# A change to a kernel

A Trainium2 kernel in raw Bass. Each change is traced through the code before it is run; then its result is given, and at the end why.

## The inputs

From the reference program:

~~~python
D_MODEL = 1024
BATCH = 1
SEQ = 256
DEPTH = 2
N_HEADS = 16
HEAD_DIM = 64
ATTN_DIM = N_HEADS * HEAD_DIM
ROT_DIM = HEAD_DIM // 4
ROPE_THETA = 500000.0
D_FF = 2816
FFN_RESIDUAL_WEIGHT = 0.5
N_A_LAYERS = DEPTH // 2
N_B_LAYERS = DEPTH - N_A_LAYERS
DILATION_PAIRS = ((128, 1), (512, 4), (2048, 16))
MOBA_BLOCK = 256
MOBA_TOPK = 3
MOBA_Q_CHUNK = 32
RMS_EPS = 1e-6
N_HEADS_2 = D_MODEL // HEAD_DIM
N_A = max(1, DEPTH // 2)
N_B = DEPTH - N_A
DECAY_LORA = 64
AAA_LORA = 64
MV_LORA = 32
GATE_LORA = 160
N_GROUPS = 4
EXP_PER_GROUP = 8
N_EXPERTS = N_GROUPS * EXP_PER_GROUP
TOP_K = 2
D_EXPERT = 512
EXPERT_BLOCK = 128
Q_BLOCK = 128
DEEPNORM_ALPHA = (2 * DEPTH) ** 0.25
DEEPNORM_BETA = (8 * DEPTH) ** -0.25
LN_EPS = 1e-5
GN_EPS = 64e-5
QK_EPS = 1e-6
_drawn_inputs = setup_inputs
def setup_inputs(seed=0):
    out = dict(first_inputs(seed))
    for name, value in second_inputs(seed + 1).items():
        if name != "x":
            out[name + "_2"] = value
    return out
def setup_inputs(seed=0):
    import zlib
    import numpy as np
    out = dict(_drawn_inputs(seed))
    spreads = {}
    factors = {'ffn1_norm': 2.936,
     'mix_norm': 4.013,
     'ffn2_norm': 3.53,
     'kv_norm': 5.969,
     'ada_b_2': 3.335,
     'rw_w1_2': 8.0,
     'rw_w2_2': 8.0,
     'rw_a0_2': 3.789,
     'rw_a1_2': 4.847,
     'rw_a2_2': 4.551,
     'rw_kk_2': 7.821,
     'rw_ka_2': 4.831,
     'rw_gn_g_2': 7.006,
     'rw_gn_b_2': 5.946,
     'kv_ada_w_2': 4.991,
     'kv_ada_b_2': 8.0,
     'kv_knorm_2': 8.0,
     'fx_qnorm_2': 8.0,
     'moe_bgrp_2': 5.873,
     'moe_bexp_2': 8.0}
    for name, (base, spread) in spreads.items():
        noise = np.random.default_rng([zlib.crc32(name.encode()), seed]).standard_normal(out[name].shape)
        drawn = base * np.exp(spread * noise) if base else spread * noise
        out[name] = __import__('jax').numpy.asarray(drawn.astype(out[name].dtype))
    for name, factor in factors.items():
        out[name] = (out[name] * factor).astype(out[name].dtype)
    return out
~~~

## The kernel

This version passes the check below. Parts that the changes do not touch are left out, as marked.

~~~python
from contextlib import ExitStack, contextmanager
import numpy as np
import concourse.bass as bass
from concourse import mybir
F32 = mybir.dt.float32
I32 = mybir.dt.int32
U32 = mybir.dt.uint32
ALU = mybir.AluOpType
ACT = mybir.ActivationFunctionType
AX = mybir.AxisListType
P = 128
SEQ, D = 256, 1024
TB = SEQ // P
KC = D // P
H, HD = 16, 64
# ... lines 16 to 21 left out
BANK = 512
# ... lines 23 to 25 left out
GN_EPS = 64e-5
QK_EPS = 1e-6
ALPHA = float((2 * 2) ** 0.25)
DECAY = float(np.exp(-0.5))
ROT = HD // 4
HALF = ROT // 2
THETA = 500000.0
DILATIONS = ((128, 1), (512, 4), (2048, 16))
CH = 64
# ... lines 35 to 49 left out
    row, col = p[:, None], p[None, :]
# ... lines 51 to 90 left out
    def take(self, dmas=1):
        slot = self.pos % R
        self.lots[slot] += 16 * dmas
        self.pos += 1
        if self.i is None:
            return slot, self.lots[slot], self.pos
        return slot, self.i * (16 * self.per // R) + self.lots[slot], self.i * self.per + self.pos
# ... lines 98 to 106 left out
PROJ = [("qkv_a", 6, "act"), ("wo_a", 2, "dve"), ("kv_b", 4, "act"), ("q_b", 2, "act"), ("wo_b", 2, "dve"),
# ... lines 108 to 110 left out
PROJ_AT, PROJ_TAKES, PROJ_DONE, _b = {}, [], [], 0
_taken, _sums = {"act": 0, "dve": 0}, 0
for _name, _k, _eng in PROJ:
    PROJ_AT[_name] = _b
    _b += _k
    for _ in range(_k):
        PROJ_DONE.append(_sums)
        _sums += TB
# ... lines 119 to 125 stand in the diff
NROW = 6
PAIRS = N_EXP // 2
PROJ_N = {n: k for n, k, _ in PROJ}
# ... lines 129 to 134 stand in the diff
    ctx = ExitStack()
    with ctx:
        def sb(name, shape, dt=F32):
            return ctx.enter_context(nc.sbuf_tensor(name, shape, dt))
        def sem(name):
            return ctx.enter_context(nc.semaphore(name))
        ring = sb("ring", [P, R, UNIT])
        X = sb("X", [P, TB, D])
        xt = sb("xt", [P, KC, SEQ])
        const = sb("const", [P, NCONST])
        gains = sb("gains", [P, len(GAINS) * KC])
        B = [sb(f"B{i}", [P, TB, D]) for i in range(10)]
# ... lines 147 to 157 left out
        bank = [ctx.enter_context(nc.psum_tensor(f"bank{i}", [P, BANK], F32)) for i in range(8)]
        Xn = B[0]
        Q, K, V = B[1], B[2], B[3]
        QT = B[4][:].rearrange("p a (b c) -> p (a b) c", c=SEQ)
        KT = B[5][:].rearrange("p a (b c) -> p (a b) c", c=SEQ)
# ... lines 163 to 165 left out
        ff_h_t = [work[:, 1, 256 * i:256 * (i + 1)] for i in range(4)]
# ... lines 167 to 178 left out
        rR, rK, rV, rG, rA, rS, rKK = B[1], B[2], B[3], B[4], B[5], B[6], B[0]
# ... lines 180 to 183 left out
        AR = fm(B[6]).rearrange("p r (x t) -> p r x t", x=2)
# ... lines 185 to 189 left out
        rk_t = [_tiles[0:9], _tiles[9:18]]
        rk_n = [_tiles[18][:, 0:256], _tiles[18][:, 256:512]]
# ... lines 192 to 194 left out
        def tiny(i, n):
            return small_s[:, i:i + n]
        small_s = sb("small_s", [P, 256])
        cs = tiny(100, KC)
        hs_sum, hs_root, hs_inv, bonus = [tiny(112 + 32 * i, 32) for i in range(4)]
        rms_m, rms_r, rms_i = [[tiny(6 * i + 2 * j, 2) for i in range(2)] for j in range(3)]
        at_max, at_bias, at_sum, at_inv = [[tiny(16 + 8 * i + 2 * j, 2) for i in range(3)] for j in range(4)]
        rows = sb("rows", [P, NROW, D])
        bc = [rows[:, i, :] for i in range(NROW)]
# ... lines 204 to 232 left out
        fQ, fK, fV, fG, fGT = B[1], B[2], B[3], B[0], fm(B[9])
# ... lines 234 to 238 left out
        fx_b, fx_kn, fx_qn = fx[:, 0, 864:880], fx[:, 0, 880:944], fx[:, 0, 944:1008]
# ... lines 240 to 243 left out
        for name in TRANS:
            tr_source.setdefault(name, Xn)
# ... lines 246 to 251 stand in the diff
        mod_chain = sem("mod_chain")
# ... lines 253 to 263 left out
        tr_src = sem("tr_src")
# ... lines 265 to 269 left out
        pj_dve = sem("pj_dve")
        ff_gu = sem("ff_gu")
        ff_silu = sem("ff_silu")
        ff_h = sem("ff_h")
        ff_down = sem("ff_down")
        ff_out = sem("ff_out")
# ... lines 276 to 288 left out
        rk_z = sem("rk_z")
        rk_f = sem("rk_f")
# ... lines 291 to 301 left out
        rk_pe = [sem(f"rk_pe{i}") for i in range(2)]
# ... lines 303 to 335 left out
        fx_z1 = sem("fx_z1")
# ... lines 337 to 342 stand in the diff
        done = sem("done")
# ... lines 344 to 346 left out
        def rk_wait(eng, who, g, name):
            s, names = {"pe": (rk_pe, RK_PE), "dve": (rk_dve, RK_DVE), "act": (rk_act, RK_ACT)}[who]
            eng.wait_ge(s[g % 2], (g // 2) * len(names) + names.index(name) + 1)
        def rk_heads(g):
            return [(2 * par + pp, par, pp, 2 * (g % 4) + pp, 2 * (2 * (g % 4) + pp) + par)
                    for par in range(2) for pp in range(2)]
# ... lines 353 to 364 left out
            def link(self, ins):
                self.n += 1
                ins.then_inc(self.s, 1)
                self.eng.wait_ge(self.s, self.n)
# ... lines 369 to 371 left out
        def wait_taken(eng, b):
            who, n = PROJ_TAKES[b]
            eng.wait_ge(pj_act if who == "act" else pj_dve, n)
# ... lines 375 to 384 stand in the diff
                for c0, src in parts:
                    n = int(np.prod(src.shape[1:]))
                    dst = ring[0:src.shape[0], slot, c0:c0 + n]
                    if len(src.shape) == 3:
                        dst = dst.rearrange("p (a b) -> p a b", a=src.shape[1])
                    sp.dma_start(dst, src).then_inc(w_landed[slot], 16)
# ... lines 391 to 409 left out
            def finish():
                sp.wait_ge(x_final, 1)
                sp.dma_start(out.rearrange("(h p) d -> p h d", p=P), X[:]).then_inc(done, 16)
                sp.wait_ge(done, 16)
            ffn_n(0)
            panels(A["a_w_qkv"][0], 6)
            panels(A["a_w_o"][0], 2)
            ffn_n(1)
            panels(A["kv_w"], 4)
            ffn_n(2)
            panels(A["b_w_q"][0], 2)
            panels(A["b_w_o"][0], 2)
            ffn_n(3)
            for i in range(3):
                panels(A["rw_rkv_2"][0, i], 2)
            load((0, A["rw_w1_2"][0].rearrange("(k p) n -> p k n", p=P)),
                 (512, A["rw_a1_2"][0].rearrange("(k p) n -> p k n", p=P)), (1024, A["rw_w2_2"][0]))
            load((0, A["rw_g1_2"][0].rearrange("(k p) n -> p k n", p=P)))
            load((0, A["rw_a2_2"][0]), (1024, A["rw_g2_2"][0][0:P]))
            load((0, A["rw_g2_2"][0][P:P + 32]))
            panels(A["rw_wo_2"][0], 2)
            def moe(l):
                g = A["moe_wgate_2"][l].rearrange("(i e) (u k p) n -> i e u p k n", e=2, u=2, p=P)
                u = A["moe_wup_2"][l].rearrange("(i e) (u k p) n -> i e u p k n", e=2, u=2, p=P)
                d = A["moe_wdown_2"][l].rearrange("(i e) (u c p) n -> i e u p c n", e=2, u=2, p=P)
                with cur.loop(sp, PAIRS, 12) as i:
# ... lines 436 to 440 left out
                with overflowed(sp, l):
                    with sp.Fori(0, N_EXP) as i:
                        sp.wait_ge(ov_step[l], i + 1)
                        for j in range(3):
                            for half in range(2):
                                dst = ring[:, 2 * j + half, :]
                                src = w[j][i, :, half]
                                sp.dma_start(dst.rearrange("p (k n) -> p k n", k=src.shape[1]), src)\
                                    .then_inc(ov_landed[l], 16)
                    sp.wait_ge(ov_step[l], N_EXP + 1)
            moe(0)
            panels(A["kv_w_2"], 4)
            panels(A["fx_wqg_2"][0], 4)
            panels(A["fx_wo_2"][0], 2)
            moe(1)
            finish()
        @block.tensor
        def _(pe):
            cur = Cursor()
            owed = [0]
            pe.sem_inc(w_free, R)
# ... lines 462 to 465 left out
            def mm(out, lhsT, rhs, start=True, stop=True, signal=None, transpose=False, tile=None):
                if transpose:
                    ins = pe.transpose(out, lhsT, rhs)
                else:
                    ins = pe.matmul(out, lhsT, rhs, start=start, stop=stop, skip_group_check=True)
                if signal is not None:
                    ins.then_inc(signal, 1)
                elif owed[0]:
                    ins.then_inc(w_free, owed[0])
                    owed[0] = 0
            def mod_sums(r):
# ... lines 477 to 481 left out
                for b in range(4):
                    mm(bank[4 + b][0:1, :], cst("upto", TB, SEQ)[:, 0, SEQ - 1:SEQ], mod_acc[r % 2][:, b * BANK:(b + 1) * BANK],
                       signal=mod_pe)
            def transposes(name):
                n = TRANS_AT[name]
# ... lines 487 to 492 stand in the diff
                        pe.wait_ge(mod_take, 4 * MODS.index(name) + b + 1)
                    elif n:
                        pe.wait_ge(tr_act if b < 2 else tr_dve, 2 * (n - 1) + b % 2 + 1)
                    for k in (2 * b, 2 * b + 1):
                        for h in range(TB):
                            c = (k % 2) * SEQ + h * P
                            mm(bank[4 + b][:, c:c + P], src[:, h, k * P:(k + 1) * P], ident, transpose=True,
                               signal=tr_pe if k % 2 and h else None)
            def transposed(name):
                pe.wait_ge(tr_act, 2 * TRANS_AT[name] + 2)
                pe.wait_ge(tr_dve, 2 * TRANS_AT[name] + 2)
            def project(name, lhs, halves=TB):
                first = PROJ_AT[name]
                for b in range(first, first + PROJ_N[name]):
                    if b >= 2:
                        wait_taken(pe, b - 2)
                    for u in range(2):
                        s = unit()
                        w = ring[:, s, :].rearrange("p (k n) -> p k n", k=4)
                        for h in range(halves):
                            for k in range(4):
                                kk = 4 * u + k
                                mm(bank[2 * (b % 2) + h][:, :], lhs(kk, h), w[:, k, :], kk == 0, kk == KC - 1,
                                   signal=None if k < 3 or (u == 0 and h < halves - 1) else pj_pe if u else w_free)
                    owed[0] += 1
            def tokens_of(buf):
                return lambda k, h: buf[:, k, h * P:(h + 1) * P]
            def gate_up(q0, i=None):
# ... lines 521 to 523 left out
                for c in range(2):
                    q = q0 + c
                    if q >= 4:
                        pe.wait_ge(ff_h, q - 3 if i is None else i * 4 + (q - 3))
                    for w, o in ((wg, 0), (wu, SEQ)):
                        for k in range(KC):
# ... lines 530 to 532 left out
                            mm(bank[4 + q % 4][:, o:o + SEQ], w[:, k, c * P:(c + 1) * P], xt[:, k, :],
                               k == 0, k == KC - 1, signal=sig)
                owed[0] += 1
# ... lines 536 to 551 stand in the diff
                q = 2 * NSLAB * n
# ... lines 553 to 757 left out
            def rk_transposes(t):
# ... lines 759 to 763 left out
                for x, (s0, s1) in enumerate(((rKK, rR), (rA, rK))):
                    if t == 0:
                        pe.wait_ge(lg_act, 4)
                    for b in range(4):
                        for r in (2 * b, 2 * b + 1):
                            for y, src in enumerate((s0, s1)):
                                c = (r % 2) * SEQ + y * P
                                mm(bank[4 * x + b][:, c:c + P], src[:, t, r * P:(r + 1) * P], ident, transpose=True,
                                   signal=wt_pe if r % 2 and y else None)
                pe.wait_ge(wt_act, 4 * t + 4)
                pe.wait_ge(wt_dve, 4 * t + 4)
            def rk_bank(g, x):
                return bank[4 * (g % 2) + x]
            def four(g, x, lhs, rhs, sig):
                for i in range(4):
# ... lines 779 to 784 stand in the diff
                if act:
# ... lines 786 to 797 left out
            def s_k(g):
                need(g, dve="de")
                for i, par, pp, r, h in rk_heads(g):
                    q = slice(HD * par, HD * par + HD)
                    mm(rk_bank(g, par)[:, pp * SEQ:(pp + 1) * SEQ], BK[q, r, 1, :],
# ... lines 803 to 813 stand in the diff
            def s_d4(g):
# ... lines 815 to 841 left out
                four(g, 1, 7, 4, True)
# ... lines 843 to 851 stand in the diff
                       signal=rk_pe[g % 2] if i == 3 else None)
# ... lines 853 to 866 left out
            def s_z(c):
                def step(g):
                    need(g, f"u_{c}")
                    t = slice(CH * c, CH * c + CH)
                    for i, par, pp, r, h in rk_heads(g):
                        o = rk_bank(g, 2)[HD * par:HD * par + HD, pp * HD:(pp + 1) * HD]
                        hc = slice(h * HD, (h + 1) * HD)
                        mm(o, rA[t, g // 4, hc], rk_t[g % 2][5][t, i * HD:(i + 1) * HD], True, False)
                        mm(o, rK[t, g // 4, hc], rV[t, g // 4, hc], False, True,
# ... lines 876 to 887 stand in the diff
            project("qkv_a", tokens_of(xt))
            transposes("q_a")
            transposes("k_a")
            transposed("k_a")
            wait_taken(pe, PROJ_AT["qkv_a"] + 5)
# ... lines 893 to 906 left out
            attention(1, QT, KT, V)
            attended(1)
            project("wo_b", tokens_of(OT))
            ffn(3)
            transposes("mix_r")
            transposed("mix_r")
            for n, name in enumerate(("rwkv_r", "rwkv_k", "rwkv_v")):
                pe.wait_ge(xi_set, n + 1)
                project(name, tokens_of(xi[n % 2]))
            s3, s4 = low_rank()
            pe.wait_ge(rk_f, 1)
            wait_taken(pe, PROJ_AT["lora_a"] + 1)
            for h in range(TB):
                for j in range(2):
                    mm(bank[2 * h + j][:, :], cst("decay_upto"), rS[:, h, j * BANK:(j + 1) * BANK],
                       signal=rk_c if h and j else None)
# ... lines 923 to 943 left out
            transposes("y_r")
            transposed("y_r")
            project("wo_r", tokens_of(xt))
            moe(0)
            pe.wait_ge(mo_acc, 4 * PAIRS)
            transposes("kv_f")
            transposed("kv_f")
            project("kv_f", tokens_of(xt))
            b = PROJ_AT["forget"]
            wait_taken(pe, b - 2)
            pe.wait_ge(fx_landed, 64)
            for h in range(TB):
# ... lines 956 to 969 stand in the diff
            attention(2, QT, KT, fV, bias=True)
            attended(2)
            project("wo_f", tokens_of(OT))
            moe(1)
        @block.scalar
        def _(act):
            def transposes(name, dst, gain_name=None):
                n = TRANS_AT[name]
                for b in range(2):
                    act.wait_ge(tr_pe, 4 * n + b + 1)
                    if gain_name:
                        for k in (2 * b, 2 * b + 1):
                            ins = act.activation(dst[:, k, :], bank[4 + b][:, (k % 2) * SEQ:(k % 2 + 1) * SEQ],
                                                 ACT.Copy, scale=gain(gain_name, k))
                    else:
                        ins = act.activation(dst[:, 2 * b:2 * b + 2, :], pair_of(bank[4 + b]), ACT.Copy)
                    ins.then_inc(tr_act, 1)
# ... lines 987 to 995 left out
# ... lines 996 to 1004 stand in the diff
            def columns(*bufs):
                return lambda j, h: bufs[j // 2][:, h, (j % 2) * BANK:(j % 2 + 1) * BANK]
            def silu(q, i=None):
                for c in range(2):
                    n = q + c
                    act.wait_ge(ff_gu, n + 1 if i is None else i * 4 + (n + 1))
                    if n >= 2:
                        act.wait_ge(ff_h, n - 1 if i is None else i * 4 + (n - 1))
# ... lines 1013 to 1039 left out
            def moe(l):
# ... lines 1041 to 1074 left out
                with overflowed(act, l):
                    act.wait_ge(ov_step[l], 1)
                    with act.Fori(0, N_EXP) as i:
                        for t in range(TB):
                            act.wait_ge(ov_gu[l], i * 2 + (t + 1))
                            act.activation(ov_h[t], bank[2 * t][:, :], ACT.Silu).then_inc(ov_silu[l], 1)
# ... lines 1081 to 1087 stand in the diff
            ffn(0)
            mod_row(0)
            root(1)
            transposes("mix_a", xt, "mix_0")
            take("qkv_a", columns(Q, K, V))
# ... lines 1093 to 1116 left out
            transposes("ffn3", xt, "ffn2_1")
            ffn(3)
            mod_row(6)
            root(7)
            transposes("mix_r", xt)
            take("rwkv_r", columns(rR))
            take("rwkv_k", columns(rK))
            take("rwkv_v", columns(rV))
            for n, (o, i, f) in enumerate(((lo[0:64, 0:SEQ], bank[4][0:64, 0:SEQ], ACT.Tanh),
                                           (lo[0:64, SEQ:2 * SEQ], bank[5][0:64, 0:SEQ], ACT.Copy),
# ... lines 1127 to 1130 left out
            act.wait_ge(rk_z, 1)
            act.activation(rS[:], rS[:], ACT.Sigmoid).then_inc(rk_f, 1)
# ... lines 1133 to 1168 left out
            for duo in range(4):
                if duo % 2 == 0:
                    for b in range(4):
                        act.wait_ge(wt_pe, 8 * (duo // 2) + b + 1)
                        act.activation(AR[:, 2 * b:2 * b + 2, :, :].rearrange("p r x t -> p (r x t)"), bank[b][:, :],
                                       ACT.Copy).then_inc(wt_act, 1)
# ... lines 1175 to 1179 left out
            n = quarter(3)[2]
            act.activation(hs_root[:, n:n + 8], hs_sum[:, n:n + 8], ACT.Sqrt).then_inc(gn_root, 1)
            transposes("y_r", xt)
            root(8)
            moe(0)
# ... lines 1185 to 1203 stand in the diff
            root(10)
            moe(1)
            root(11)
        @block.vector
        def _(dve):
            ch = Chain(dve, dve_chain)
            link = ch.link
            def row(name):
                n = ROWS.index(name)
                dve.wait_ge(row_landed[n % NROW], 16 * (n // NROW + 1))
                return bc[n % NROW]
            def row_done(ins, name):
                n = ROWS.index(name)
                ins.then_inc(row_free[n % NROW], 1)
                dve.wait_ge(row_free[n % NROW], n // NROW + 1)
            def modulate(tag):
                sc = row("sc_" + tag)
                for h in range(TB):
                    ins = dve.scalar_tensor_tensor(out=Xn[:, h, :], in0=sc, scalar=1.0, in1=X[:, h, :],
                                                   op0=ALU.add, op1=ALU.mult)
                row_done(ins, "sc_" + tag)
                sh = row("sh_" + tag)
                for h in range(TB):
                    ins = dve.tensor_tensor(Xn[:, h, :], Xn[:, h, :], sh, ALU.add)
                row_done(ins, "sh_" + tag)
                dve.engine_nop().then_inc(tr_src, 1)
            def layer_norm(n, tag, Y_, proj=None, mod=None, trans=None):
# ... lines 1231 to 1261 left out
                if mod:
# ... lines 1263 to 1271 left out
                    dve.sem_inc(row_free[ROWS.index("sh_" + mod) % NROW], 1)
# ... lines 1273 to 1277 left out
            def norm_bias(n):
                b = row(f"ln_b{n}")
# ... lines 1280 to 1298 stand in the diff
                    dve.wait_ge(tr_pe, 4 * n + b + 1)
                    if gain_name:
                        for k in (2 * b, 2 * b + 1):
                            ins = dve.tensor_scalar(dst[:, k, :], bank[4 + b][:, (k % 2) * SEQ:(k % 2 + 1) * SEQ],
                                                    gain(gain_name, k), None, ALU.mult)
                    else:
                        ins = dve.tensor_copy(dst[:, 2 * b:2 * b + 2, :], pair_of(bank[4 + b]))
                    ins.then_inc(tr_dve, 1)
            def hidden(q, i=None):
                for c in range(2):
                    n = q + c
                    dve.wait_ge(ff_silu, n + 1 if i is None else i * 4 + (n + 1))
                    dve.tensor_tensor(ff_h_t[n % 4], ff_silu_t[n % 2], bank[4 + n % 4][:, SEQ:2 * SEQ],
                                      ALU.mult).then_inc(ff_h, 1)
            def ffn(n):
                q = 2 * NSLAB * n
                hidden(q)
# ... lines 1316 to 1338 stand in the diff
                    x1, x2 = v[:, h, :, 0:HALF], v[:, h, :, HALF:ROT]
# ... lines 1340 to 1402 left out
            def take(name, dst):
                first = PROJ_AT[name]
                for j in range(PROJ_N[name]):
                    for h in range(TB):
                        dve.wait_ge(pj_pe, PROJ_DONE[first + j] + h + 1)
                        dve.tensor_copy(dst(j, h), bank[2 * ((first + j) % 2) + h][:, :]).then_inc(pj_dve, 1)
                wait_taken(dve, first + PROJ_N[name] - 1)
            def columns(*bufs):
                return lambda j, h: bufs[j // 2][:, h, (j % 2) * BANK:(j % 2 + 1) * BANK]
# ... lines 1412 to 1479 left out
            def moe(l):
# ... lines 1481 to 1535 left out
                with overflowed(dve, l):
# ... lines 1537 to 1539 left out
                    with dve.Fori(0, N_EXP) as i:
# ... lines 1541 to 1543 left out
                        for t in range(TB):
# ... lines 1545 to 1550 left out
                            ins.then_inc(ov_acc[l], 1)
# ... lines 1552 to 1559 stand in the diff
            transposes("mix_a", xt, "mix_0")
            wait_taken(dve, PROJ_AT["qkv_a"] + 1)
            rotate(Q, "q_a")
            wait_taken(dve, PROJ_AT["qkv_a"] + 3)
# ... lines 1564 to 1581 left out
            wait_taken(dve, PROJ_AT["q_b"] + 1)
# ... lines 1583 to 1586 left out
            normalise(6, "ffn3")
# ... lines 1588 to 1599 stand in the diff
            dve.tensor_tensor(xxT[:, :, 1:SEQ], xt[:, :, 0:SEQ - 1], xt[:, :, 1:SEQ], ALU.subtract)
            link(dve.tensor_scalar(xxT[:, :, 0:1], xt[:, :, 0:1], -1.0, None, ALU.mult))
            dve.wait_ge(mod_out[0], 16 * (len(MODS) // 2 + 1))
            for n, m in enumerate((0, 2, 3, 1, 4, 5)):
                if 2 <= n < 5:
                    dve.wait_ge(pj_pe, PROJ_DONE[PROJ_AT[("rwkv_k", "rwkv_v", "lora_w")[n - 2]]])
# ... lines 1606 to 1786 left out
            dve.tensor_scalar(hs_sum[:, hs], hs_sum[:, hs], 1.0 / HD, GN_EPS, ALU.mult, ALU.add).then_inc(gn_var, 1)
# ... lines 1788 to 1790 left out
            link(dve.tensor_tensor(y, y, rG[:, h, c], ALU.mult))
            dve.tensor_tensor(y, y, gn_t[1], ALU.add).then_inc(tr_src, 1)
            transposes("y_r", xt)
            layer_norm(0, "m0", B[1], proj="wo_r", mod="f0", trans="moe0")
            moe(0)
            layer_norm(1, "f0", Yacc, mod="kv", trans="kv_f")
# ... lines 1797 to 1802 stand in the diff
                dve.wait_ge(pj_pe, PROJ_DONE[b] + h + 1)
                dve.tensor_tensor(fx_z[0][:, h, :], bank[2 * (b % 2) + h][:, 0:H], fx_b, ALU.add).then_inc(pj_dve, 1)
# ... lines 1805 to 1810 stand in the diff
                n = 16 if x == 3 else 32
                ins = dve.scalar_tensor_tensor(out=fx_ls[:, :, 32 * x:32 * x + 16], in0=fx_z[0], scalar=0.0, in1=fx_z[1],
                                               op0=ALU.min, op1=ALU.subtract)
# ... lines 1814 to 1831 stand in the diff
            attention(2, cst("mask_causal", TB, SEQ), bias=True)
            layer_norm(2, "m1", B[1], proj="wo_f", mod="f1", trans="moe1")
            moe(1)
            layer_norm(3, "f1", Yacc)
            norm_gain(3)
            norm_bias(3)
            dve.engine_nop().then_inc(x_final, 1)
        @block.gpsimd
        def _(pool):
# ... lines 1841 to 1916 left out
            def mix_rows(n, mod):
                names = f"ln_g{n}", f"ln_b{n}", "sc_" + mod, "sh_" + mod
                for x in names:
                    pool.wait_ge(row_landed[ROWS.index(x) % NROW], 16 * (ROWS.index(x) // NROW + 1))
                g, b, sc, sh = [bc[ROWS.index(x) % NROW] for x in names]
# ... lines 1922 to 1926 left out
                ch.link(pool.tensor_tensor(sc, sc, g, ALU.mult))
# ... lines 1928 to 1934 stand in the diff
                if n == 4:
# ... lines 1936 to 1943 left out
# ... lines 1944 to 1949 stand in the diff
                        pool.wait_ge(tr_src, TRANS_AT["y_r"] + 1)
# ... lines 1951 to 1957 left out
                    pool.dma_start(rt_b, A["rt_bias"][l].partition_broadcast(P)).then_inc(rt_landed, 16)
                if name == "sc_kv":
                    mix_rows(1, "kv")
                if name == "sc_f0":
                    pool.dma_start(fx_w, A["kv_w_2"][:, 2 * D:2 * D + H].rearrange("(k p) n -> p k n", p=P))\
                        .then_inc(fx_landed, 16)
                    for dst, src in ((fx_b, A["kv_fb_2"]), (fx_kn, A["kv_knorm_2"]), (fx_qn, A["fx_qnorm_2"][0])):
                        pool.dma_start(dst, src.partition_broadcast(P)).then_inc(fx_landed, 16)
_BIG = ["x", "ffn1_w_gate", "ffn1_w_up", "ffn1_w_down", "ffn2_w_gate", "ffn2_w_up", "ffn2_w_down", "a_w_qkv",
        "a_w_o", "kv_w", "b_w_q", "b_w_o", "final_norm"]
_BIG2 = ["ada_w_2", "ada_b_2", "ln_g_2", "ln_b_2", "rw_rkv_2", "rw_w0_2", "rw_w1_2", "rw_w2_2", "rw_a0_2", "rw_a1_2",
# ... lines 1969 to 1982 left out
    def columns(v):
        return np.asarray(v).reshape(KC, P).T
# ... lines 1985 to 1994 left out
~~~

## The check

Each version is built for the chip and then run in the instruction-level simulator with its race detector on. The run must end, and the outputs must be finite and agree with the reference within bounds. A version can fail by a data race, a semaphore race, a deadlock, NaN or inf, wrong values, a read of memory that it has not written, or a refusal by the build. The simulator fills memory that was never written with NaN and refuses most reads of bytes that still belong to an earlier tile. The race detector takes semaphore waits and drains, with what follows from them, as order. Queue order serves between TensorE's matmuls and transposes, except in the row-tile case below; on another engine it does not order a compute instruction's write after an earlier compute instruction's read, whatever the distance. It also counts as data races, when nothing orders them, two engines on one PSUM bank and 32-partition quadrant, reads included; two matmuls from different row tiles of one tiling mode into one bank and quadrant; and two Pool instructions in which different Q7 cores both read or both write the same 16 partitions, the cores being counted from each operand's start partition. A wait on an engine's compute instruction covers its earlier compute instructions. Most reads of SBUF or PSUM bytes last written under another tensor's name are refused, padding included.

## Change 1, to the kernel above

~~~diff
--- before.py
+++ after.py
@@ -119,7 +119,7 @@
         _taken[_eng] += TB
         PROJ_TAKES.append((_eng, _taken[_eng]))
 TRANS = ["ffn0", "mix_a", "q_a", "k_a", "ffn1", "kv", "k_b", "ffn2", "mix_b", "q_b", "ffn3",
-         "mix_r", "y_r", "moe0", "kv_f", "k_f", "mix_f", "q_f", "g_f", "moe1"]
+         "mix_r", "y_r", "moe0", "kv_f", "mix_f", "k_f", "q_f", "g_f", "moe1"]
 ROWS = ["final_norm", "sh_m0", "sc_m0", "w0", "a0", "k_k", "k_a", "r_k", "gn_g", "gn_b", "gt_m0", "ln_g0", "ln_b0",
         "sh_f0", "sc_f0", "gt_f0", "ln_g1", "ln_b1", "sh_kv", "sc_kv", "sh_m1", "sc_m1", "gt_m1", "ln_g2", "ln_b2",
         "sh_f1", "sc_f1", "gt_f1", "ln_g3", "ln_b3"]
@@ -129,6 +129,7 @@
 TRANS_AT = {n: i for i, n in enumerate(TRANS)}
 MODS = ["mix_a", "q_a", "ffn1", "kv", "mix_b", "ffn3", "mix_r"]
 MODW = 2048
+NORMED = ["ffn0", "mix_a", "ffn1", "kv", "ffn2", "mix_b", "ffn3"]
 MOD_ROWS = {n: D * i for i, n in enumerate(["sh_m0", "sc_m0", "gt_m0", "sh_f0", "sc_f0", "gt_f0", "sh_kv", "sc_kv",
                                             "sh_m1", "sc_m1", "gt_m1", "sh_f1", "sc_f1", "gt_f1"])}
 def build(nc, A, out):
@@ -246,6 +247,9 @@
         w_landed = [sem(f"w_landed{i}") for i in range(R)]
         w_free = sem("w_free")
         in_landed = sem("in_landed")
+        x_landed = [sem(f"x_landed{h}") for h in range(TB)]
+        nm_inv = sem("nm_inv")
+        nm_act = sem("nm_act")
         row_landed = [sem(f"row_landed{i}") for i in range(NROW)]
         row_free = [sem(f"row_free{i}") for i in range(NROW)]
         cs_set = sem("cs_set")
@@ -337,6 +341,7 @@
         fx_act = sem("fx_act")
         fx_pe = sem("fx_pe")
         fx_aug = sem("fx_aug")
+        m0_mixed = sem("m0_mixed")
         row_mixed = sem("row_mixed")
         mix_chain = sem("mix_chain")
         x_final = sem("x_final")
@@ -375,10 +380,11 @@
         @block.sync
         def _(sp):
             cur = Cursor()
+            for h in range(TB):
+                sp.dma_start(X[:, h, :], A["x"].rearrange("(h p) d -> h p d", p=P)[h]).then_inc(x_landed[h], 16)
             sp.dma_start(const[:], A["const"]).then_inc(in_landed, 16)
             sp.dma_start(gains[:], A["gains"]).then_inc(in_landed, 16)
             sp.dma_start(cs, A["c"]).then_inc(in_landed, 16)
-            sp.dma_start(X[:], A["x"].rearrange("(h p) d -> p h d", p=P)).then_inc(in_landed, 16)
             def load(*parts):
                 slot, _, pos = cur.take(len(parts))
                 sp.wait_ge(w_free, pos)
@@ -487,6 +493,8 @@
                 src = tr_source[name]
                 if name in MODS:
                     mod_sums(MODS.index(name))
+                if name in NORMED:
+                    pe.wait_ge(nm_act, NORMED.index(name) + 1)
                 pe.wait_ge(tr_src, n + 1)
                 for b in range(4):
                     if name in MODS:
@@ -536,16 +544,23 @@
             def down(q0, i=None, first=False, last=False):
                 s = unit()
                 w = ring[:, s, :].rearrange("p (c n) -> p c n", c=2)
+                if last:
+                    pe.wait_ge(ff_h, q0 + 2)
+                    for h in range(TB):
+                        for e in range(2):
+                            for c in range(2):
+                                mm(bank[2 * h + e][:, :], ff_h_t[(q0 + c) % 4][:, h * P:(h + 1) * P],
+                                   w[:, c, e * BANK:(e + 1) * BANK], False, c == 1, signal=ff_down if c else None)
+                    owed[0] += 1
+                    return
                 for c in range(2):
                     q = q0 + c
                     pe.wait_ge(ff_h, q + 1 if i is None else i * 4 + (q + 1))
                     for h in range(TB):
                         for e in range(2):
                             mm(bank[2 * h + e][:, :], ff_h_t[q % 4][:, h * P:(h + 1) * P],
-                               w[:, c, e * BANK:(e + 1) * BANK], first and c == 0, last and c == 1,
-                               signal=(ff_down if last else w_free) if c and h and e else None)
-                if last:
-                    owed[0] += 1
+                               w[:, c, e * BANK:(e + 1) * BANK], first and c == 0, False,
+                               signal=w_free if c and h and e else None)
             def ffn(n):
                 transposes(f"ffn{n}")
                 transposed(f"ffn{n}")
@@ -779,6 +794,8 @@
                     c = slice(i * P, (i + 1) * P)
                     mm(rk_bank(g, x)[:, c], rk_t[g % 2][lhs][:, c], rk_t[g % 2][rhs][:, c],
                        signal=rk_pe[g % 2] if i == 3 else None)
+            def tall(o, c, c0, lhs, i, rhs, signal):
+                mm(o[HD * c:HD * c + HD, c0:c0 + HD], lhs[:, i * P + HD * c:i * P + HD * c + HD], rhs, signal=signal)
             def need(g, dve=None, act=None):
                 if dve:
                     rk_wait(pe, "dve", g, dve)
@@ -803,11 +820,11 @@
                        AR[q, r, :, :].rearrange("p x t -> p (x t)"), signal=rk_pe[g % 2] if i == 3 else None)
             def s_ny(g):
                 need(g, dve="mk")
-                for x, tile in enumerate((5, 6)):
-                    for i, par, pp, r, h in rk_heads(g):
-                        mm(rk_bank(g, 2)[:, x * SEQ + i * HD:x * SEQ + (i + 1) * HD],
-                           rk_t[g % 2][tile][:, i * P:(i + 1) * P], rV[:, g // 4, h * HD:(h + 1) * HD],
-                           signal=rk_pe[g % 2] if x and i == 3 else None)
+                for c in range(2):
+                    for x, tile in enumerate((5, 6)):
+                        for i, par, pp, r, h in rk_heads(g):
+                            tall(rk_bank(g, 2), c, x * SEQ + i * HD, rk_t[g % 2][tile], i,
+                                 rV[:, g // 4, h * HD:(h + 1) * HD], rk_pe[g % 2] if c and x and i == 3 else None)
             def s_d2(g):
                 four(g, 0, 1, 0, True)
                 four(g, 1, 0, 1, True)
@@ -843,9 +860,10 @@
             def s_uw(g):
                 need(g, "tt", "ny")
                 tt = rk_t[g % 2][2]
-                for i, par, pp, r, h in rk_heads(g):
-                    mm(rk_bank(g, 2)[:, i * HD:(i + 1) * HD], tt[:, i * P:(i + 1) * P],
-                       rk_n[g % 2][:, i * HD:(i + 1) * HD], signal=rk_pe[g % 2] if i == 3 else None)
+                for c in range(2):
+                    for i in range(4):
+                        tall(rk_bank(g, 2), c, i * HD, tt, i, rk_n[g % 2][:, i * HD:(i + 1) * HD],
+                             rk_pe[g % 2] if c and i == 3 else None)
                 for i, par, pp, r, h in rk_heads(g):
                     mm(rk_bank(g, 3)[HD * par:HD * par + HD, pp * P:(pp + 1) * P],
                        rKK[:, g // 4, h * HD:(h + 1) * HD], tt[:, i * P:(i + 1) * P],
@@ -876,12 +894,13 @@
                            signal=rk_pe[g % 2] if i == 3 else None)
                 return step
             def s_yb(g):
-                for i, par, pp, r, h in rk_heads(g):
-                    mm(rk_bank(g, 3)[:, i * HD:(i + 1) * HD], rk_t[g % 2][8][:, i * P:(i + 1) * P],
-                       rk_t[g % 2][5][:, i * HD:(i + 1) * HD], signal=rk_pe[g % 2] if i == 3 else None)
+                for c in range(2):
+                    for i in range(4):
+                        tall(rk_bank(g, 3), c, i * HD, rk_t[g % 2][8], i, rk_t[g % 2][5][:, i * HD:(i + 1) * HD],
+                             rk_pe[g % 2] if c and i == 3 else None)
             rk_steps = [s_ab, s_k, s_ny, s_d2, s_d4, s_d8, s_at, s_t16, s_f, s_f2, s_gt, s_tt, s_uw,
                         s_u(0), s_z(0), s_u(1), s_z(1), s_yb]
-            pe.wait_ge(in_landed, 64)
+            pe.wait_ge(in_landed, 48)
             ffn(0)
             transposes("mix_a")
             transposed("mix_a")
@@ -956,14 +975,15 @@
                 for k in range(KC):
                     mm(bank[2 * (b % 2) + h][:, 0:H], xt[:, k, h * P:(h + 1) * P], fx_w[:, k, :], k == 0, k == KC - 1,
                        signal=pj_pe if k == KC - 1 else None)
+            transposes("mix_f")
+            transposed("mix_f")
+            project("qg_f", tokens_of(xt))
+            transposes("k_f")
             pe.wait_ge(fx_z1, 2)
-            transposes("k_f")
+            wait_taken(pe, PROJ_AT["qg_f"] + 3)
             mm(bank[2][0:112, 0:SEQ], fx_ls[:, 0, :], cst("upto", TB, SEQ)[:, 0, :], True, False)
             mm(bank[2][0:112, 0:SEQ], fx_ls[:, 1, :], cst("upto", TB, SEQ)[:, 1, :], False, True, signal=fx_pe)
             pe.wait_ge(fx_z1, 3)
-            transposes("mix_f")
-            transposed("mix_f")
-            project("qg_f", tokens_of(xt))
             transposes("q_f")
             transposes("g_f")
             transposed("g_f")
@@ -996,9 +1016,12 @@
             def root(n):
                 act.wait_ge(rms_ms, n + 1)
                 act.activation(rms_r[n % 2], rms_m[n % 2], ACT.Sqrt).then_inc(rms_root, 1)
-            def take(name, dst):
+                if n < len(NORMED):
+                    act.wait_ge(nm_inv, n + 1)
+                    act.activation(Xn[:, 1, :], X[:, 1, :], ACT.Copy, scale=rms_i[n % 2][:, 1:2]).then_inc(nm_act, 1)
+            def take(name, dst, blocks=None):
                 first = PROJ_AT[name]
-                for j in range(PROJ_N[name]):
+                for j in blocks or range(PROJ_N[name]):
                     for h in range(TB):
                         act.wait_ge(pj_pe, PROJ_DONE[first + j] + h + 1)
                         act.activation(dst(j, h), bank[2 * ((first + j) % 2) + h][:, :], ACT.Copy).then_inc(pj_act, 1)
@@ -1081,7 +1104,7 @@
                         for t in range(TB):
                             act.wait_ge(ov_t[l], i * 2 + (t + 1))
                             act.activation(ov_hT[t], bank[4 + t][:, :], ACT.Copy).then_inc(ov_te[l], 1)
-            act.wait_ge(in_landed, 64)
+            act.wait_ge(in_landed, 48)
             act.activation(cs, cs, ACT.Silu).then_inc(cs_set, 1)
             root(0)
             transposes("ffn0", xt, "ffn1_0")
@@ -1185,19 +1208,20 @@
             root(9)
             transposes("kv_f", xt)
             take("kv_f", columns(fK, fV))
+            transposes("mix_f", xt)
             act.wait_ge(fx_z1, 1)
             act.activation(fx_z[1], fx_z[1], ACT.Exp, scale=-1.0).then_inc(fx_act, 1)
             act.wait_ge(fx_act, 1)
             act.activation(fx_z[1], fx_z[1], ACT.Ln, bias=1.0).then_inc(fx_act, 1)
             act.wait_ge(rk_z, 6)
             act.activation(hs_root, hs_sum, ACT.Sqrt).then_inc(rk_f, 1)
-            transposes("k_f", KT)
-            transposes("mix_f", xt)
-            take("qg_f", columns(fQ, fG))
+            take("qg_f", columns(fQ), blocks=(0, 1))
+            act.wait_ge(rk_z, 7)
+            act.activation(hs_root, hs_sum, ACT.Sqrt).then_inc(rk_f, 1)
+            take("qg_f", columns(fQ, fG), blocks=(2, 3))
             act.wait_ge(pj_act, PROJ_TAKES[PROJ_AT["qg_f"] + 3][1])
             act.activation(fG[:], fG[:], ACT.Sigmoid).then_inc(fx_act, 1)
-            act.wait_ge(rk_z, 7)
-            act.activation(hs_root, hs_sum, ACT.Sqrt).then_inc(rk_f, 1)
+            transposes("k_f", KT)
             transposes("q_f", QT)
             transposes("g_f", fGT)
             attention(2, take_out=False)
@@ -1280,19 +1304,20 @@
                 for h in range(TB):
                     ins = dve.tensor_tensor(X[:, h, :], X[:, h, :], b, ALU.add)
                 row_done(ins, f"ln_b{n}")
-            def mean_square(n, src=X):
-                for h in range(TB):
-                    ins = dve.tensor_tensor_reduce(Xn[:, h, :], src[:, h, :], src[:, h, :], 1.0, 0.0, ALU.mult,
-                                                   ALU.add, rms_m[n % 2][:, h:h + 1])
-                link(ins)
+            sq = tiny(92, 4).rearrange("p (h e) -> p h e", h=TB)
+            def squares(h, e):
+                c = slice(e * BANK, (e + 1) * BANK)
+                link(dve.tensor_tensor_reduce(Xn[:, h, c], X[:, h, c], X[:, h, c], 1.0, 0.0, ALU.mult, ALU.add,
+                                              sq[:, h, e:e + 1]))
+            def mean_square(n):
+                link(dve.tensor_tensor(rms_m[n % 2], sq[:, :, 0], sq[:, :, 1], ALU.add))
                 dve.tensor_scalar(rms_m[n % 2], rms_m[n % 2], 1.0 / D, RMS_EPS, ALU.mult, ALU.add).then_inc(rms_ms, 1)
                 dve.wait_ge(rms_root, n + 1)
-                link(dve.reciprocal(rms_i[n % 2], rms_r[n % 2]))
             def normalise(n, name):
                 mean_square(n)
-                for h in range(TB):
-                    ins = dve.tensor_scalar(Xn[:, h, :], X[:, h, :], rms_i[n % 2][:, h:h + 1], None, ALU.mult)
-                ins.then_inc(tr_src, 1)
+                dve.reciprocal(rms_i[n % 2], rms_r[n % 2]).then_inc(nm_inv, 1)
+                dve.wait_ge(nm_inv, n + 1)
+                dve.tensor_scalar(Xn[:, 0, :], X[:, 0, :], rms_i[n % 2][:, 0:1], None, ALU.mult).then_inc(tr_src, 1)
             def transposes(name, dst, gain_name=None):
                 n = TRANS_AT[name]
                 for b in (2, 3):
@@ -1316,23 +1341,23 @@
                 with dve.Fori(0, (NSLAB - 1) // 2) as i:
                     hidden(q + 2, i)
                     hidden(q + 4, i)
-                dve.wait_ge(ff_down, n + 1)
                 for h in range(TB):
                     for e in range(2):
+                        dve.wait_ge(ff_down, 4 * n + 2 * h + e + 1)
                         x = X[:, h, e * BANK:(e + 1) * BANK]
-                        ins = dve.scalar_tensor_tensor(out=x, in0=bank[2 * h + e][:, :], scalar=0.5, in1=x,
-                                                       op0=ALU.mult, op1=ALU.add)
-                ins.then_inc(ff_out, 1)
-                dve.wait_ge(ff_out, n + 1)
+                        dve.scalar_tensor_tensor(out=x, in0=bank[2 * h + e][:, :], scalar=0.5, in1=x,
+                                                 op0=ALU.mult, op1=ALU.add).then_inc(ff_out, 1)
+                        dve.wait_ge(ff_out, 4 * n + 2 * h + e + 1)
+                        squares(h, e)
             def add_projection(name):
                 first = PROJ_AT[name]
                 for j in range(2):
                     for h in range(TB):
                         dve.wait_ge(pj_pe, PROJ_DONE[first + j] + h + 1)
                         x = X[:, h, j * BANK:(j + 1) * BANK]
-                        ins = dve.tensor_tensor(x, bank[2 * ((first + j) % 2) + h][:, :], x, ALU.add)
-                        ins.then_inc(pj_dve, 1)
-                dve.wait_ge(pj_dve, PROJ_TAKES[first + 1][1])
+                        dve.tensor_tensor(x, bank[2 * ((first + j) % 2) + h][:, :], x, ALU.add).then_inc(pj_dve, 1)
+                        dve.wait_ge(pj_dve, PROJ_TAKES[first + j][1] - TB + h + 1)
+                        squares(h, j)
             def rotate(buf, name):
                 v = buf[:].rearrange("p t (h d) -> p t h d", d=HD)
                 for h in range(TB):
@@ -1552,8 +1577,12 @@
                             dve.wait_ge(ov_acc[l], i * 2 + (t + 1))
                         dve.sem_inc(ov_step[l], 1)
                     dve.wait_ge(ov_step[l], N_EXP + 1)
-            dve.wait_ge(in_landed, 64)
+            for h in range(TB):
+                dve.wait_ge(x_landed[h], 16)
+                for e in range(2):
+                    squares(h, e)
             normalise(0, "ffn0")
+            dve.wait_ge(in_landed, 48)
             transposes("ffn0", xt, "ffn1_0")
             ffn(0)
             normalise(1, "mix_a")
@@ -1588,12 +1617,23 @@
             transposes("ffn3", xt, "ffn2_1")
             ffn(3)
             mean_square(7)
+            link(dve.reciprocal(rms_i[1], rms_r[1]))
+            dve.wait_ge(m0_mixed, 2)
+            sc, sh = row("sc_m0"), row("sh_m0")
+            for h in range(TB):
+                ins = dve.scalar_tensor_tensor(out=Xn[:, h, :], in0=X[:, h, :], scalar=rms_i[1][:, h:h + 1],
+                                               in1=sc, op0=ALU.mult, op1=ALU.mult)
+            row_done(ins, "sc_m0")
+            for h in range(TB):
+                ins = dve.tensor_tensor(Xn[:, h, :], Xn[:, h, :], sh, ALU.add)
+            ins.then_inc(tr_src, 1)
+            dve.wait_ge(tr_src, TRANS_AT["mix_r"] + 1)
+            dve.sem_inc(row_free[ROWS.index("sh_m0") % NROW], 1)
             g = row("final_norm")
             for h in range(TB):
                 ins = dve.scalar_tensor_tensor(out=X[:, h, :], in0=X[:, h, :], scalar=rms_i[1][:, h:h + 1],
                                                in1=g, op0=ALU.mult, op1=ALU.mult)
             row_done(ins, "final_norm")
-            modulate("m0")
             transposes("mix_r", xt)
             dve.wait_ge(tr_act, 2 * TRANS_AT["mix_r"] + 2)
             dve.wait_ge(tr_dve, 2 * TRANS_AT["mix_r"] + 2)
@@ -1797,6 +1837,7 @@
             norm_gain(1)
             transposes("kv_f", xt)
             norm_bias(1)
+            modulate("m1")
             dve.wait_ge(fx_landed, 64)
             b = PROJ_AT["forget"]
             for h in range(TB):
@@ -1805,6 +1846,7 @@
             wait_taken(dve, b)
             link(dve.tensor_scalar(fx_z[1], fx_z[0], -1.0, None, ALU.mult))
             dve.tensor_tensor(fx_z[1], fx_z[0], fx_z[1], ALU.max).then_inc(fx_z1, 1)
+            transposes("mix_f", xt)
             link(dve.memset(fx_ls, 0.0))
             dve.wait_ge(fx_act, 2)
             for x in range(4):
@@ -1814,18 +1856,16 @@
             ins.then_inc(fx_z1, 1)
             wait_taken(dve, PROJ_AT["kv_f"] + 1)
             head_norm(fK, fx_kn, 15)
+            wait_taken(dve, PROJ_AT["qg_f"] + 1)
+            head_norm(fQ, fx_qn, 16)
+            dve.wait_ge(fx_act, 3)
+            dve.engine_nop().then_inc(tr_src, 1)
+            transposes("k_f", KT)
             dve.wait_ge(fx_pe, 1)
             f = bank[2][0:112, 0:SEQ]
             dve.tensor_scalar(aug_f[0:112], f, cst("aug_val")[0:112], cst("aug_one")[0:112], ALU.mult, ALU.add)
             link(dve.tensor_scalar(aug_r[0:112], f, cst("aug_one")[0:112], -1.0, ALU.mult, ALU.mult))
             dve.tensor_scalar(aug_r[0:112], aug_r[0:112], cst("aug_val")[0:112], None, ALU.add).then_inc(fx_z1, 1)
-            transposes("k_f", KT)
-            modulate("m1")
-            transposes("mix_f", xt)
-            wait_taken(dve, PROJ_AT["qg_f"] + 1)
-            head_norm(fQ, fx_qn, 16)
-            dve.wait_ge(fx_act, 3)
-            dve.engine_nop().then_inc(tr_src, 1)
             transposes("q_f", QT)
             transposes("g_f", fGT)
             dve.wait_ge(fx_z1, 3)
@@ -1928,7 +1968,7 @@
                 pool.sem_inc(row_mixed, 1)
             for n, name in enumerate(ROWS):
                 if n == 1:
-                    pool.wait_ge(in_landed, 64)
+                    pool.wait_ge(in_landed, 48)
                     pool.wait_ge(cs_set, 1)
                     for r in range(len(MODS) - 1):
                         mod_columns(r)
@@ -1944,6 +1984,13 @@
                 if n >= NROW:
                     pool.wait_ge(row_free[n % NROW], n // NROW)
                 pool.dma_start(bc[n % NROW], row_source(name).partition_broadcast(P)).then_inc(row_landed[n % NROW], 16)
+                if name == "sc_m0":
+                    i = ROWS.index("final_norm")
+                    pool.wait_ge(row_landed[i], 16)
+                    pool.wait_ge(row_landed[n], 16)
+                    pool.tensor_scalar(bc[n], bc[n], 1.0, None, ALU.add).then_inc(m0_mixed, 1)
+                    pool.wait_ge(m0_mixed, 1)
+                    pool.tensor_tensor(bc[n], bc[n], bc[i], ALU.mult).then_inc(m0_mixed, 1)
                 if name in ("sc_f0", "sc_f1"):
                     l = int(name[4])
                     if l == 0:
~~~

### Trace

**Step 1. Hunks in order.**
- TRANS: "mix_f" moves to index 15 and "k_f" to 16.
- NORMED: seven names. New semaphores x_landed[2], nm_inv, nm_act, m0_mixed.
- Sync: X loads by halves, and in_landed now reaches 48.
- PE transposes: a wait on nm_act.
- PE `down`: the last slab runs bank by bank, four ff_down per FFN.
- PE `tall`: s_ny, s_uw and s_yb split into two 64-partition halves.
- PE tail: mix_f and qg_f come before k_f and the fx sums in bank 2.
- ACT: `root` scales Xn[:,1,:]; `take` gains `blocks`; tail reordered.
- DVE: `squares` into sq (small_s 92..95), new mean_square, normalise, ffn and add_projection; new m0 modulation; tail reordered.
- Pool: bc[2] becomes (1+sc_m0)*final_norm.

**Step 2. Loads.** in_landed gets const, gains and cs, 3×16 = 48, and the four printed waits ask 48. X[:,h,:] is covered by `dve.wait_ge(x_landed[h], 16)` before `squares(h, e)`. ACT reads X[:,1,:] only after nm_inv, which DVE raises after both x_landed waits. DVE needs gains first in `transposes("ffn0"...)`, after its in_landed wait. The Trainium skill warns, on the DMA page, against two DMAs in flight sharing a semaphore when an intermediate count is trusted; here each X half has its own and 48 is the full sum. Closed.

**Step 3. `down(last=True)`.** For bank 2h+e, c=0 then c=1 accumulate with start False, and c=1 signals. Sequence of ff_down for n=0: 1 (bank 0), 2 (bank 1), 3 (bank 2), 4 (bank 3); DVE waits 4n+2h+e+1 = 1, 2, 3, 4; for n=3, 13 to 16. DVE reads bank 0 while PE writes bank 1: different banks, no collision. The first c=0 matmul has signal None and so would carry any owed w_free, as `elif owed[0]` says, but nothing is owed there; the slab's own debt is added before `return`. ff_h q0+2 covers both hidden tiles. Each DVE add increments ff_out once, 4 per FFN, and waits 4n+2h+e+1 before `squares` reads X. Closed.

**Step 4. Shared normalise.** n=0: DVE raises rms_ms to 1; ACT sqrt raises rms_root; DVE reciprocal raises nm_inv to 1; ACT waits 1 and writes Xn[:,1,:], nm_act 1; DVE writes Xn[:,0,:], tr_src 1. PE waits nm_act 1 and tr_src 1. Last, n=6: "ffn3" has NORMED index 6, wait 7. n=7 skips the ACT branch, since `n < len(NORMED)` is 7<7.

Does ACT's Xn write race with DVE squares? Squares before it are linked and precede nm_inv. Squares after it wait for ff_down or pj_pe, from PE instructions behind the nm_act wait. The same path orders ACT's read of X[:,1,:] before DVE's next X write. For kv then ffn2 DVE itself waits for no ff_down or pj_pe in between; but DVE `transposes("kv"...)` waits tr_pe for the last bank, and those transposes stand behind nm_act. Copy with a [P,1] scale is already used with `gain`. Closed.

**Step 5. Is sq ever stale?** Norms 0 (initial squares), 1 (ffn 0), 2 (wo_a), 3 (ffn 1), 4, 5 (ffn 2), 6 (wo_b), 7 (ffn 3). Norm 4 has no refresh, but X does not change between the kv and ffn2 norms, so the sums of ffn 1 still hold. Columns 92..95 clear the printed ranges: rms 0..11, at 16..45 or so, cs 100..107, hs 112 up. Other tiny() calls, if any, are left out. The two partial sums are linked before the add.

**Step 6. add_projection.** The wait is PROJ_TAKES[first+j][1]-2+h+1: with T the total after block j, T-1 then T. Each names the add just issued. Squares now write Xn=B[0] while PE still reads OT for block 1. Whether OT lies in B[0] is on left-out lines. Printed lines show no alias.

**Step 7. `tall`.** For c=1: out partitions 64..127, lhsT columns i*128+64..+127, K=128, rhs [128,64]: the second half of the same product. All use full rows, so no pair is from different row tiles. As the Trainium skill's PSUM page says, a first matmul clears only bits, not data; nothing in these groups accumulates, so repeated start=True is harmless. One signal per old signal: s_ny at c=1,x=1,i=3; s_uw at c=1,i=3, then the W group's own; s_yb once. Closed.

**Step 8. m0 rows.** Pool at n=2 waits row_landed[0] and [2], adds 1, waits m0_mixed 1, multiplies by bc[0], m0_mixed 2. DVE waits 2, then Xn = X·inv·(1+sc)·g, then + sh, equal to the old order. `row_done(ins,"sc_m0")` waits before the in-place add and before X is rewritten, so X's write follows its read. tr_src becomes 12 = TRANS_AT["mix_r"]+1, waited before row_free[1] is raised. The reload of slot 0 (k_a) waits row_free[0], which DVE raises after m0_mixed 2, so Pool's read of bc[0] is ordered too. Pool's new waits depend only on DMAs already issued. Closed.

**Step 9. Tail: counts.** tr_src: kv_f 15, modulate m1 16 = mix_f, K norm 17 = k_f, Q norm 18 = q_f, nop 19 = g_f, if head_norm raises it once as the old sequence needs (its body is left out). modulate writes Xn after `transposes("kv_f", xt)` saw the last tr_pe, so PE's reads are done. Rows 20 and 21 reload slots 2 and 3, freed by sc_f0 and gt_f0 before.

**Step 10. Tail: deadlock.** PE: forget, mix_f (needs tr_src 16, kv_f evictions), both evictions, qg_f. ACT: kv_f, mix_f, Exp after fx_z1 1, Ln, then rk_z 6. DVE: forget, fx_z1 1, mix_f, fx_act 2, fx_z1 2, K norm giving rk_z 6, then waits for qg_f blocks 0 and 1. ACT takes these; PE blocks 2 and 3 wait only for them. DVE Q norm gives rk_z 7; ACT sqrt, takes 2 and 3, sigmoid, fx_act 3. DVE nop, then k_f evictions; PE's k_f transposes need tr_src 17 and mix_f evictions only. PE then needs fx_z1 2 and all four blocks taken, writes bank 2, fx_pe; DVE raises fx_z1 to 3; PE goes on to q_f. No cycle.

**Step 11. Tail: memory.** xt is overwritten for mix_f after forget's matmuls, which precede the transposes on PE. fG=B[0] is written by ACT after qg_f, behind the mix_f transposes. Could head_norm(fK) use Xn as scratch, now holding m1 rows? In the old order the same function ran on fQ while ACT filled fG=B[0] and PE read xt, so neither can be its scratch. Bank 2 has no other reader when the sums are written: `wait_taken(pe, PROJ_AT["qg_f"] + 3)`.

**Step 12. Weighing.** No fault was found on the printed lines. The riskiest new access is ACT's write of Xn[:,1,:] beside DVE, closed by `pe.wait_ge(nm_act, NORMED.index(name) + 1)`. The left-out places (OT's buffer, other tiny columns) leave some doubt. The forecast is that the version passes.

Verdict before the run: it passes the check (chance of passing: 83 in 100).

### Result

The version passed the check.

## Why change 1 passed

A near version deadlocked:

~~~text
DeadlockException: Deadlock detected!
simulate(): machine quiescent with 18 timeline(s) still parked — deadlock:
  core 0 I-129: parked on SemWait { wait: SyncWait { sync_type: semaphore, id: 106, ant_name: Some("w_free"), wait_mode: sem_ge_imm, wait_value: Some(39), wait_reg: None }, receive_overhead_ns: 0 }
  core 0 I-5780: parked on SemWait { wait: SyncWait { sync_type: semaphore, id: 133, ant_name: Some("mod_pe"), wait_mode: sem_ge_imm, wait_value: Some(1), wait_reg: None }, receive_overhead_ns: 4 }
[cut]
~~~

From that version to this one (the hunks that bear on the fault; 21 others are left out):

~~~diff
--- before.py
+++ after.py
@@ -500,8 +492,8 @@
                 n = TRANS_AT[name]
                 src = tr_source[name]
+                if name in MODS:
+                    mod_sums(MODS.index(name))
                 if name in NORMED:
                     pe.wait_ge(nm_act, NORMED.index(name) + 1)
-                if name in MODS:
-                    mod_sums(MODS.index(name))
                 pe.wait_ge(tr_src, n + 1)
                 for b in range(4):
~~~

The place most likely to break is the new PE wait in `transposes`. For "mix_a", `nm_act` must reach 2, and ACT raises it in `root(1)`, which ACT's program places after `mod_row(0)`.

In the passing version PE runs `mod_sums(MODS.index(name))` first, and its matmuls raise `mod_pe`; only then comes `pe.wait_ge(nm_act, NORMED.index(name) + 1)`. ACT can then leave `mod_row(0)` and reach `root(1)`.

The near version had these two statements in the other order. PE stopped at the `nm_act` wait, before the matmuls that raise `mod_pe`. The message shows I-5780 parked on `mod_pe` at 1, the first such increment. That instruction is likely ACT's wait in `mod_row(0)`, whose body is left out; the cut message does not show PE's own wait. I-129, parked on `w_free` at 39, is likely the weight loader starved by the stopped PE.

The rule comes from the code: each engine runs its waits in program order, so a wait placed before the increment that its producer needs closes a cycle.

The `tall` lines run long after the first `mod_pe`.

On a chip. No chip run of this version is shown, and a pass in the simulator leaves that open.

The trace in hindsight. Step 4 carried the forecast, but it ran n=0, whose "ffn0" is not in MODS, and never set the `nm_act` wait against `mod_sums` and `mod_row(0)`: the riskiest order went unexamined.

Step 5, "16..45 or so": the printed `at_` ranges end at column 39; 92..95 is still clear of them.

Step 8, "depend only on DMAs already issued": one new wait, `pool.wait_ge(m0_mixed, 1)`, is on Pool's own add.

Step 10, "wait only for them": `project` also calls `unit()` for weights.

Steps 6, 9, 10 and 11 lean on left-out lines (OT's buffer, `head_norm`); step 4 also on the unprinted DVE eviction for kv. The pass settles those doubts for the check.

To carry over. When a new wait is added to one engine's helper, check for each name that uses it that the awaited engine can reach its increment without anything the waiting engine issues only after that wait.
